# A change to a kernel

A Trainium2 kernel in raw Bass. Each change is traced through the code before it is run; then its result is given, and at the end why.

## The inputs

From the reference program:

~~~python
D_MODEL = 1024
BATCH = 1
SEQ = 512
DEPTH = 1
DEC_BATCH = 1
DEC_SEQ = 1024
PAST_LEN = 128
HEAD_DIM = 64
N_HEADS = D_MODEL // HEAD_DIM
A_HEADS = N_HEADS // 2
A_KV_HEADS = 2
A_GROUP = A_HEADS // A_KV_HEADS
A_RADIUS = 128
B_HEADS = N_HEADS - A_HEADS
B_DILATIONS = ((128, 1), (512, 4), (2048, 16))
A_WIDTH = A_HEADS * HEAD_DIM
A_KV_WIDTH = A_KV_HEADS * HEAD_DIM
B_WIDTH = B_HEADS * HEAD_DIM
MIX_WIDTH = A_WIDTH + B_WIDTH
IN_WIDTH = A_WIDTH + 2 * A_KV_WIDTH + 3 * B_WIDTH
N_EXPERTS = 16
N_GROUPS = 4
EXPERTS_PER_GROUP = N_EXPERTS // N_GROUPS
TOP_K = 2
D_EXPERT = 256
D_SHARED = 256
DEEPNORM_ALPHA = (2 * DEPTH) ** 0.25
DEEPNORM_BETA = (8 * DEPTH) ** -0.25
LN_EPS = 1e-5
RMS_EPS = 1e-6
kernel_name = "hybrid_bidir_window_dilated_moe_encoder"
_drawn_inputs = setup_inputs
def setup_inputs(seed: int = 0) -> dict:
    key = jax.random.key(seed)
    ks = jax.random.split(key, 22)
    nrm = jax.random.normal
    f32 = jnp.float32
    col_scale = jnp.concatenate([
        jnp.ones((A_WIDTH + A_KV_WIDTH,), f32),
        jnp.full((A_KV_WIDTH,), DEEPNORM_BETA, f32),
        jnp.ones((2 * B_WIDTH,), f32),
        jnp.full((B_WIDTH,), DEEPNORM_BETA, f32)])
    return {
        "x_prompt": nrm(ks[0], (BATCH, SEQ, D_MODEL), f32),
        "x_sample": nrm(ks[1], (DEC_BATCH, DEC_SEQ, D_MODEL), f32),
        "w_in": nrm(ks[2], (DEPTH, D_MODEL, IN_WIDTH), f32) * D_MODEL ** -0.5 * col_scale,
        "sink_a": nrm(ks[3], (DEPTH, A_HEADS), f32),
        "norm_a": 1.0 + 0.02 * nrm(ks[4], (DEPTH, A_WIDTH), f32),
        "norm_b": 1.0 + 0.02 * nrm(ks[5], (DEPTH, B_WIDTH), f32),
        "w_out": nrm(ks[6], (DEPTH, MIX_WIDTH, D_MODEL), f32) * MIX_WIDTH ** -0.5 * DEEPNORM_BETA,
        "ln1_g": 1.0 + 0.02 * nrm(ks[7], (DEPTH, D_MODEL), f32),
        "ln1_b": 0.02 * nrm(ks[8], (DEPTH, D_MODEL), f32),
        "w_router": nrm(ks[9], (D_MODEL, N_EXPERTS), f32) * D_MODEL ** -0.5,
        "router_bias": 0.01 * nrm(ks[10], (N_EXPERTS,), f32),
        "w_gate": nrm(ks[11], (DEPTH, N_EXPERTS, D_MODEL, D_EXPERT), f32) * D_MODEL ** -0.5,
        "w_up": nrm(ks[12], (DEPTH, N_EXPERTS, D_MODEL, D_EXPERT), f32) * D_MODEL ** -0.5,
        "w_down": nrm(ks[13], (DEPTH, N_EXPERTS, D_EXPERT, D_MODEL), f32) * D_EXPERT ** -0.5 * DEEPNORM_BETA,
        "ws_gate": nrm(ks[14], (DEPTH, D_MODEL, D_SHARED), f32) * D_MODEL ** -0.5,
        "ws_up": nrm(ks[15], (DEPTH, D_MODEL, D_SHARED), f32) * D_MODEL ** -0.5,
        "ws_down": nrm(ks[16], (DEPTH, D_SHARED, D_MODEL), f32) * D_SHARED ** -0.5 * DEEPNORM_BETA,
        "ln2_g": 1.0 + 0.02 * nrm(ks[17], (DEPTH, D_MODEL), f32),
        "ln2_b": 0.02 * nrm(ks[18], (DEPTH, D_MODEL), f32),
    }
def setup_inputs(seed=0):
    import zlib
    import numpy as np
    out = dict(_drawn_inputs(seed))
    spreads = {}
    factors = {}
    for name, (base, spread) in spreads.items():
        noise = np.random.default_rng([zlib.crc32(name.encode()), seed]).standard_normal(out[name].shape)
        drawn = base * np.exp(spread * noise) if base else spread * noise
        out[name] = __import__('jax').numpy.asarray(drawn.astype(out[name].dtype))
    for name, factor in factors.items():
        out[name] = (out[name] * factor).astype(out[name].dtype)
    return out
~~~

## The kernel

This version passes the check below. Parts that the changes do not touch are left out, as marked.

~~~python
import numpy as np
import concourse.bass as bass
from concourse import mybir
from contextlib import ExitStack
FP32 = mybir.dt.float32
FP32R = mybir.dt.float32r
I32 = mybir.dt.int32
U32 = mybir.dt.uint32
ALU = mybir.AluOpType
ACT = mybir.ActivationFunctionType
AX = mybir.AxisListType
P = 128
D = 1024
KD = D // P
SEQS = ((0, 512), (512, 1024))
TOKENS = 1536
TILES = TOKENS // P
GROUPS = TOKENS // 512
HD = 64
PAIRS = 4
OW = HD + 2
NE = 16
NGRP = 4
DE = 256
# ... lines 25 to 30 left out
SHARED_TILES = TOKENS // ST
SLOT_TILES = (2 * TOKENS + NE * (ST - 1)) // ST // 2 * 2 + 2
MIN_PAIRS = 2 * TOKENS // ST // 2
# ... lines 34 to 39 stand in the diff
    slopes = np.exp2(-8.0 * h / 16).astype(np.float32)
    p = np.arange(P)[:, None]
    hd8 = np.float32(8.0)
    def table(step, ok, slope, mult=None):
        t = -slope * np.abs(step).astype(np.float32)
        if mult is not None:
            t = t + np.log(np.maximum(mult, 1)).astype(np.float32)
# ... lines 47 to 51 left out
    tab_a = np.stack([np.stack([table(rel_a, np.abs(rel_a) <= A_RADIUS, slopes[0::2][i + 4 * half])
                                for half in range(2)], 1) for i in range(PAIRS)])
    tab_1 = np.stack([np.stack([table(rel_1, np.abs(rel_1) <= B_RADIUS, slopes[1::2][2 * i + half])
                                for half in range(2)], 1) for i in range(PAIRS)])
    tab_2 = np.stack([np.stack([table(4 * rel_2, mult2 > 0, slopes[1::2][2 * i + half], mult2)
# ... lines 57 to 65 left out
def encoder_layer(nc, x, w_in, sink, norm_a, norm_b, w_out, ln1_g, ln1_b, w_router, router_bias,
# ... lines 67 to 73 left out
    with ctx:
        def isb(name, *shape):
            return ctx.enter_context(nc.sbuf_tensor(name, list(shape), I32))
        def cut(tensor):
            at = [0]
            def take(*dims):
                n = int(np.prod(dims))
                v = tensor[:, at[0]:at[0] + n]
                at[0] += n
                assert at[0] <= tensor.shape[1], (tensor.name, at[0])
                if len(dims) == 2:
                    v = v.rearrange("p (a b) -> p a b", b=dims[1])
                if len(dims) == 3:
                    v = v.rearrange("p (a b c) -> p a b c", b=dims[1], c=dims[2])
                return v
            def move(word):
                at[0] = word
            return take, move
        keep = ctx.enter_context(nc.sbuf_tensor("keep", [P, 1088], FP32))
        take, _ = cut(keep)
# ... lines 94 to 98 left out
        w_rt = take(KD, NE)
        rbias = take(NE)
        nsink = take(8)
        gains = take(KD)
        minus_half = take(1)
# ... lines 104 to 109 left out
        rq_i = isb("rq_i", P, 2, TILES * 2)
        idtab = isb("idtab", P, COLS)
        ntil_i = isb("ntil_i", P, NE)
# ... lines 113 to 151 stand in the diff
            x1s = take(2, D)
            res = take(D)
            x1T = take(KD, P)
            odt = take(2, 3 * PAIRS * 2 * OW)
            om = take(2, D)
            xr = take(2, D)
# ... lines 158 to 168 left out
            oT_hi, oT_lo = split_pair(phase, "oT", 2 * D)
        GU = KD * 2 * DE
        d_work = ctx.enter_context(nc.sbuf_tensor("d_work", [P, RAW + TILES * D], FP32))
        take, _ = cut(d_work)
# ... lines 173 to 178 left out
        with ExitStack() as phase:
            r_work = phase.enter_context(nc.sbuf_tensor("r_work", [P, 2 * GU], FP32))
            take, _ = cut(r_work)
# ... lines 182 to 201 left out
        gu0 = split_pair(ctx, "w_gu0", GU)
        xg_hi, xg_lo = split_pair(ctx, "xgT", KD * 2 * P)
        wd_hi, wd_lo = split_pair(ctx, "w_dn", 2 * D)
        h_hi, h_lo = split_pair(ctx, "hT", 2 * 512)
        xg = ctx.enter_context(nc.sbuf_tensor("xg", [P, 2, D], FP32))
        gu1 = split_pair(ctx, "w_gu1", GU)
        w_gu = (gu0, gu1)
        take, move = cut(d_work)
        ob = take(2, D)
        ln2g = take(D)
        ln2b = take(D)
        zb = take(D)
# ... lines 214 to 229 stand in the diff
            hx_made h_hi h_lo dx_made y_read0 y_read1 y_st0 y_st1 y_all
            cum_need cum_made cum_read ej_ready id_need idm_made table_ready ids_col gathers_begun g_ld
            gcol_ready ln2_loaded z_var z_eps z_rstd fin_ready out_st0 out_st1""".split()
        names += [f"e_add{t}" for t in range(TILES)]
        S = {n: ctx.enter_context(nc.semaphore(n)) for n in names}
        block = ctx.enter_context(nc.Block())
        kinds = []
        for half in range(2):
            hp = slice(HD * half, HD * half + HD)
            for s0, L in SEQS:
                for j in range(L // P):
                    k0, k1 = max(0, P * (j - 1)), min(L, P * (j + 2))
                    off = k0 - P * (j - 1)
                    kinds.append((0, half, s0 // P + j, QA[hp, s0 + P * j:s0 + P * j + P],
                                  KA[hp, s0 + k0:s0 + k1], k1 - k0, tA[:, half, off:off + k1 - k0],
                                  [(P, Va[:, (s0 + k0) // P + c, hp]) for c in range((k1 - k0) // P)]))
        for half in range(2):
# ... lines 247 to 257 left out
        for half in range(2):
# ... lines 259 to 279 left out
        def pslot(n):
            return bank[6 + n % 2]
        @block.sync
        def _(sp):
# ... lines 284 to 286 left out
            od_t = o_d.rearrange("(t p) d -> t p d", p=P)
            w_cols = w_in.rearrange("(k p) c -> p k c", p=P)
# ... lines 289 to 306 stand in the diff
                    nb = L // P
                    mid = vb_d[s0 + 64:s0 + L - 64, cs].rearrange("(t p) c -> p t c", p=P)
# ... lines 309 to 312 left out
            def load_v2(i):
                cs = bass.ds(i * P, P)
# ... lines 315 to 320 left out
            def load_x(t, s):
                sp.wait_ge(S["xt_made"], t - 1)
                sp.dma_start(xin[:, s, :], x_t[t]).then_inc(x_ld[s], 16)
# ... lines 324 to 364 stand in the diff
              .then_inc(S["y_zeroed"], 16)
            def store_o(kind, i):
                c0 = (2 * PAIRS * kind) * OW
                sem = S[("oA_st", "o1_st", "o2_st")[kind]]
                cs = bass.ds(i * (2 * OW) + c0, 2 * OW)
                flat = ost[kind].rearrange("p t h e -> p t (h e)")
                if kind < 2:
                    sp.dma_start(o_d[:, cs].rearrange("(t p) e -> p t e", p=P), flat).then_inc(sem, 16)
                    return
                sp.dma_start(o_d[0:512, cs].rearrange("(s r) e -> s r e", r=4), flat[:, 0:4, :]).then_inc(sem, 16)
                for b in range(2):
                    sp.dma_start(o_d[512 + 512 * b:1024 + 512 * b, cs].rearrange("(s r) e -> s r e", r=4),
# ... lines 377 to 391 stand in the diff
                store_o(1, i)
                if not last:
                    load_v1(i + 1)
                    sp.wait_ge(S["biased"], i * UNITS + 72)
                    sp.dma_start(t2, tab_2[i + 1]).then_inc(S["t2_loaded"], 16)
# ... lines 397 to 400 left out
            with sp.Fori(0, PAIRS - 1) as i:
                pair(i, False)
            pair(PAIRS - 1, True)
            sp.wait_ge(S["oA_st"], 16 * PAIRS + 16)
            sp.wait_ge(S["o1_st"], 16 * PAIRS + 16)
            sp.wait_ge(S["o2_st"], 48 * PAIRS + 48)
            od_ld, xr_ld = (S["od_ld0"], S["od_ld1"]), (S["xr_ld0"], S["xr_ld1"])
            sp.wait_ge(S["o_ready"], 18 * PAIRS)
            sp.wait_ge(S["pT_ready"], UNITS * PAIRS)
# ... lines 410 to 418 left out
            def c_step(t, s, ok):
# ... lines 420 to 422 left out
                if ok(1):
                    if not isinstance(t, int) or t > 0:
                        sp.wait_ge(S["res_done"], t)
                    sp.dma_start(xr[:, 1 - s, :], x_t[t + 1]).then_inc(xr_ld[1 - s], 16)
            for t in range(2):
                c_step(t, t, lambda d: True)
                if t == 0:
                    sp.wait_ge(S["wo_lo"], KD)
# ... lines 431 to 438 left out
            for q in range(SHARED_TILES):
# ... lines 440 to 445 left out
                if q == 4:
                    sp.wait_ge(S["ej_ready"], 1)
                    sp.wait_ge(S["wg_lo"], KD)
                    first = sp.value_load(ej_i[0:1, 0:1], min_val=0, max_val=NE - 1)
# ... lines 450 to 465 left out
            sp.dma_start(ln2g, ln2_g.partition_broadcast(P)).then_inc(S["ln2_loaded"], 16)
            sp.dma_start(ln2b, ln2_b.partition_broadcast(P)).then_inc(S["ln2_loaded"], 16)
# ... lines 468 to 474 left out
        def _(pe):
            def transposes(src, banks, sem):
                for c in range(KD):
# ... lines 478 to 483 stand in the diff
                pe.wait_ge(x_ld[s], 16 * n)
# ... lines 485 to 499 stand in the diff
                xt(2 * i + 2, 0, i + 2)
                vproj(2 * i + 1, 1)
# ... lines 502 to 521 stand in the diff
                    pe.wait_ge(S["proj_ready"], 6 + i * 9)
                if u == 24:
                    pe.wait_ge(S["proj_ready"], 12 + i * 9)
                nc.tensor.matmul(bank[u % 2][:, 0:n], q, k, start=True, stop=True).then_inc(S["qk_made"], 1)
            def pT(u, i):
                kind, half, tile, q, k, n, tab, v = kinds[u]
                pe.wait_ge(S["exp_done"], i * UNITS + u + 1)
                at = [sum(r for r, _ in v[:c]) for c in range(len(v))]
# ... lines 530 to 534 left out
            def pv(u, i):
# ... lines 536 to 541 left out
                o = bank[4 + (u // 4) % 2][:, HD * (u % 4):HD * (u % 4) + HD]
                for c, (r, rows) in enumerate(v):
# ... lines 544 to 547 left out
            def pair(i, last):
                for g in range(UNITS):
# ... lines 550 to 553 left out
                    todo = [m for m in PLAN.get(g, []) if m[0] < 6 or not last]
                    for j, (n, k) in enumerate(todo):
# ... lines 556 to 565 stand in the diff
                        pT(0, i + 1)
                    pv(g, i)
# ... lines 568 to 570 left out
            with pe.Fori(0, PAIRS - 1) as i:
                pair(i, False)
            pair(PAIRS - 1, True)
# ... lines 574 to 583 stand in the diff
                    pe.wait_ge(S["wo_lo"], KD)
                else:
                    pe.wait_ge(S["res_done"], t)
                for k in range(KD):
                    for c in range(2):
                        a, b = s * D + k * P, k * D + 512 * c
                        last = three(bank[c][:], oT_hi[:, a:a + P], oT_lo[:, a:a + P],
                                     wo_hi[:, b:b + 512], wo_lo[:, b:b + 512], k == 0, k == KD - 1)
                last.then_inc(S["op_made"], 1)
            def x1t(t, s, first=False, banks=bank[2:4]):
                pe.wait_ge(S["x1_ready"], t + 1)
                if not first:
                    pe.wait_ge(S["x1T_ready"], t)
                transposes(x1s[:, s, :], banks, S["x1T_made"])
            def ot(t, s, first=False):
                pe.wait_ge(S["om_ready"], t + 1)
                if not first:
                    pe.wait_ge(S["oT_lo"], t)
# ... lines 602 to 642 left out
            def dgu(q, s, n):
# ... lines 644 to 648 left out
                else:
                    pe.wait_ge(S["res_done"], TILES)
                w_hi, w_lo = (whole(w, 2 * DE) for w in w_gu[1 if n < SHARED_TILES else s])
                x_hi, x_lo = whole(xg_hi, 2 * P), whole(xg_lo, 2 * P)
# ... lines 653 to 716 left out
            with pe.Fori(0, more) as i:
# ... lines 718 to 724 left out
        def _(act):
            def copy(o, i):
                return nc.scalar.activation(o, i, ACT.Copy)
            def two_banks(dst, banks, sem):
                copy(dst[:, 0:4, :], banks[0][:].rearrange("p (k c) -> p k c", c=P))
                copy(dst[:, 4:8, :], banks[1][:].rearrange("p (k c) -> p k c", c=P)).then_inc(sem, 1)
            vb_st = (S["vb_st0"], S["vb_st1"])
# ... lines 732 to 761 stand in the diff
                nc.scalar.activation(prob[:, u % 2, 0:n], prob[:, u % 2, 0:n], ACT.Exp, scale=-1.0,
                                     bias=ost[kind][:, tile, half, HD:HD + 1],
                                     accum_out=ost[kind][:, tile, half, HD + 1:HD + 2])\
                  .then_inc(S["exp_done"], 1)
            def results(q, i):
                kind, half, tile = kinds[4 * q][0:3]
                act.wait_ge(S["pv_made"], i * 18 + q + 1)
                copy(ost[kind][:, tile:tile + 4, half, 0:HD],
# ... lines 770 to 775 stand in the diff
                    if g + 2 < UNITS:
                        exps(g + 2, i)
# ... lines 778 to 783 left out
            with act.Fori(0, PAIRS - 1) as i:
                pair(i, False)
            pair(PAIRS - 1, True)
            act.wait_ge(S["o_ready"], 18 * PAIRS)
            act.wait_ge(S["oA_st"], 16 * PAIRS + 16)
            act.wait_ge(S["o1_st"], 16 * PAIRS + 16)
            act.wait_ge(S["o2_st"], 48 * PAIRS + 48)
# ... lines 791 to 801 left out
            def scaled(t, s):
# ... lines 803 to 806 left out
                last.then_inc(S["om_ready"], 1)
# ... lines 808 to 810 left out
            def high(dst, at, step, banks, sem):
# ... lines 812 to 814 left out
                copy(view[:, 4:8, :], banks[1][:].rearrange("p (k c) -> p k c", c=P)).then_inc(sem, 1)
            def oT_high(t, s):
                act.wait_ge(S["oT_made"], t + 1)
                high(oT_hi, s * D, P, bank[5:7], S["oT_hi"])
            def lg(t):
                act.wait_ge(S["lg_made"], t + 1)
                copy(logits[:, t, :], bank[4][:, 0:NE]).then_inc(S["lg_ready"], 1)
# ... lines 822 to 824 left out
            def store_x1(t, s):
                act.wait_ge(S["x1_ready"], t + 1)
                act.dma_start(x1_t[t], x1s[:, s, :]).then_inc(S["x1_st1" if s else "x1_st0"], 16)
# ... lines 828 to 843 left out
            def gu_high(n_k, k, w):
                nc.scalar.activation(w[0][:, bass.ds(k * 512, 512)], raw_gu.rearrange("p k f -> p (k f)")
                                     [:, bass.ds(k * 512, 512)], ACT.Copy).then_inc(S["wg_hi"], 1)
# ... lines 847 to 878 left out
            def dn_split(q, n, dst=wd_hi):
# ... lines 880 to 882 left out
                elif n == 0:
                    act.wait_ge(S["wd_ld"], 16)
                    act.wait_ge(S["op_made"], TILES)
# ... lines 886 to 889 left out
                for c in range(4):
                    copy(dst[:, 512 * c:512 * c + 512], flat[:, 512 * c:512 * c + 512]).then_inc(S["wd_hi"], 1)
# ... lines 892 to 907 left out
            def d_step(q, s, n, last=False):
# ... lines 909 to 932 left out
                copy(h_hi[:, s * 512:s * 512 + 512], hx[:, s, :]).then_inc(S["h_hi"], 1)
# ... lines 934 to 953 left out
            with act.Fori(0, more) as i:
# ... lines 955 to 962 left out
                act.wait_ge(S["y_st0" if half == 0 else "y_st1"], more * 32 + 80)
            act.sem_inc(S["y_all"], 1)
# ... lines 965 to 975 stand in the diff
                    dve.wait_ge(S[("ta_loaded", "t1_loaded", "t2_loaded")[kind]], i * 16 + 16)
                    first = (16, 16, 48)[kind]
                    dve.wait_ge(S[("oA_st", "o1_st", "o2_st")[kind]], i * first + first)
                dve.wait_ge(S["qk_made"], i * UNITS + u + 1)
                dve.sem_inc(S["units_begun"], 1)
                V.tensor_tensor_reduce(out=prob[:, u % 2, 0:n], in0=bank[u % 2][:, 0:n], in1=tab,
                                       scale=-(HD ** -0.5), scalar=BIG, op0=ALU.add, op1=ALU.min,
                                       accum_out=ost[kind][:, tile, half, HD:HD + 1]).then_inc(S["biased"], 1)
            def pT(u, i):
                kind, half, tile, q, k, n, tab, v = kinds[u]
                dve.wait_ge(S["pT_made"], i * UNITS + u + 1)
                if all(r == P for r, _ in v):
                    last = V.tensor_copy(probT[:, u % 2, 0:n], bank[2 + u % 2][:, 0:n])
                else:
                    for c, (r, _) in enumerate(v):
                        last = V.tensor_copy(probT[0:r, u % 2, P * c:P * c + P],
                                             bank[2 + u % 2][0:r, P * c:P * c + P])
# ... lines 993 to 998 stand in the diff
                        bias(g + 2 - UNITS, i + 1)
                    if g + 1 < UNITS:
# ... lines 1001 to 1006 left out
            with dve.Fori(0, PAIRS - 1) as i:
                pair(i, False)
            pair(PAIRS - 1, True)
            dve.wait_ge(S["wr_loaded"], 96)
            dve.wait_ge(S["o_ready"], 18 * PAIRS)
            dve.wait_ge(S["oA_st"], 16 * PAIRS + 16)
            dve.wait_ge(S["o1_st"], 16 * PAIRS + 16)
            dve.wait_ge(S["o2_st"], 48 * PAIRS + 48)
# ... lines 1015 to 1017 left out
            def low(dst, hi, at, step, banks, sem):
# ... lines 1019 to 1025 left out
                last.then_inc(sem, 1)
            def oT_low(t, s):
                dve.wait_ge(S["oT_hi"], t + 1)
                low(oT_lo, oT_hi, s * D, P, bank[5:7], S["oT_lo"])
            def residual(t, s, n):
                dve.drain()
                dve.wait_ge(S["op_made"], t + 1)
# ... lines 1033 to 1036 left out
                last.then_inc(S["res_done"], 1)
# ... lines 1038 to 1054 left out
            def merge_max(t, s, n):
# ... lines 1056 to 1062 left out
                V.tensor_tensor(mD[:, 3, :], mM[:, 0, :], nsink, ALU.subtract).then_inc(S["merge_need"], 1)
# ... lines 1064 to 1115 left out
            def gu_split(q, s, n):
                flat = raw_gu.rearrange("p k f -> p (k f)")
                w_hi, w_lo = w_gu[s]
# ... lines 1119 to 1137 left out
            def d_step(q, s, n, last=False):
# ... lines 1139 to 1151 left out
                V.tensor_tensor(hx[:, s, :], sg[:, s, :], bank[1][:], ALU.mult).then_inc(S["hx_made"], 1)
# ... lines 1153 to 1155 left out
                V.tensor_tensor(h_lo[:, s * 512:s * 512 + 512], hx[:, s, :],
                                plain(h_hi[:, s * 512:s * 512 + 512]), ALU.subtract).then_inc(S["h_lo"], 1)
# ... lines 1158 to 1186 left out
            def route_groups():
# ... lines 1188 to 1194 left out
                V.scalar_tensor_tensor(flat(msk[:, 0:TILES, :]).rearrange("p (n f) -> p n f", f=4),
                                       flat(grank).unsqueeze(2).to_broadcast([P, TILES * NGRP, 4]), 0.5,
                                       flat(rank).rearrange("p (n f) -> p n f", f=4),
                                       ALU.is_lt, ALU.mult).then_inc(S["cum_need"], 1)
# ... lines 1199 to 1289 left out
            def z_out(t, s):
# ... lines 1291 to 1294 left out
                V.scalar_tensor_tensor(zb, base[:, t, :], mv2[:, s, 0:1], ln2g, ALU.subtract, ALU.mult)
                dve.drain()
                V.scalar_tensor_tensor(ob[:, s, :], zb, rstd2[:, s, :], ln2b, ALU.mult, ALU.add)\
# ... lines 1298 to 1301 left out
                    z_stats(t + 1, (t + 1) % 2)
                z_out(t, t % 2)
# ... lines 1304 to 1326 stand in the diff
                G.tensor_tensor(dst, src, eps.to_broadcast([P, dst.shape[1]]), ALU.add)
                pool.drain()
                return G.tensor_tensor(dst, dst, minus_half.to_broadcast([P, dst.shape[1]]), ALU.pow)
            def c_step(t, s, ok, k=None):
# ... lines 1331 to 1336 left out
                if k is not None:
                    pool.wait_ge(S["wg_hi"], k + 1)
                    w = bass.ds(k * 512, 512)
                    G.tensor_tensor(gu1[1][:, w], raw_gu.rearrange("p k f -> p (k f)")[:, w],
                                    plain(gu1[0][:, w]), ALU.subtract).then_inc(S["wg_lo"], 1)
# ... lines 1342 to 1351 left out
            def gather(q, s):
                pool.wait_ge(S["xgT_made"], q * 2)
                G.tensor_copy(idc[:], idtab[:, bass.ds((q - SHARED_TILES) * 2, 2)]).then_inc(S["ids_col"], 1)
# ... lines 1355 to 1360 left out
            def weights(q):
                pool.wait_ge(S["y_read1"], q)
                G.tensor_copy(gcol, gtab[:, bass.ds((q - SHARED_TILES) * 2, 2)]).then_inc(S["gcol_ready"], 1)
# ... lines 1364 to 1380 left out
            def z_rsqrt(t, s):
                pool.wait_ge(S["z_var"], t + 1)
                G.tensor_tensor(rstd2[:, s, :], mv2[:, s, 1:2], eps_ln, ALU.add).then_inc(S["z_eps"], 1)
                pool.wait_ge(S["z_eps"], t + 1)
                G.tensor_tensor(rstd2[:, s, :], rstd2[:, s, :], minus_half, ALU.pow).then_inc(S["z_rstd"], 1)
# ... lines 1386 to 1416 left out
~~~

## The check

Each version is built for the chip and then run in the instruction-level simulator with its race detector on. The run must end, and the outputs must be finite and agree with the reference within bounds. A version can fail by a data race, a semaphore race, a deadlock, NaN or inf, wrong values, a read of memory that it has not written, or a refusal by the build. The simulator fills memory that was never written with NaN and refuses most reads of bytes that still belong to an earlier tile.

## Change 1, to the kernel above

~~~diff
--- before.py
+++ after.py
@@ -34,6 +34,8 @@
 COLS = SLOT_TILES * 2
 QA0, KA0, VA0, QB0, KB0, VB0 = 0, 512, 640, 768, 1280, 1792
 UNITS = 72
+SPLITS = (8, 24, 46)
+WO_UNIT = 40
 BIG = 3.0e38
 def constants():
     h = np.arange(1, 17, dtype=np.float32)
@@ -113,39 +115,48 @@
         ej_i = isb("ej_i", P, SLOT_TILES)
         more_i = isb("more_i", P, 2)
         idc = isb("idc", P, 2)
+        def split_pair(stack, name, words):
+            return [stack.enter_context(nc.sbuf_tensor(name + part, [P, words], FP32R))
+                    for part in ("_hi", "_lo")]
+        def whole(t, w):
+            return t[:].rearrange("p (k c) -> p k c", c=w)
+        def plain(a):
+            return a.bitcast(FP32)
         RAW = 2 * D + KD * D
         with ExitStack() as phase:
-            ab = phase.enter_context(nc.sbuf_tensor("ab", [P, 45456], FP32))
-            take, move = cut(ab)
-            w_v = take(KD, 640)
-            xin = take(2, D)
-            xts = take(2, KD, P)
-            vst = take(2, 512)
-            move(RAW)
-            xT = take(KD, TOKENS)
-            Va = take(TILES, P)
+            xT_hi, xT_lo = split_pair(phase, "xT", KD * TOKENS)
+            Va_t = phase.enter_context(nc.sbuf_tensor("Va", [P, TILES * P], FP32))
+            Va, = cut(Va_t)[0](TILES, P),
+            with ExitStack() as part:
+                wv_hi, wv_lo = split_pair(part, "w_v", KD * 640)
+                xs_hi, xs_lo = split_pair(part, "xs", 2 * D)
+                a_work = part.enter_context(nc.sbuf_tensor("a_work", [P, 3 * D + KD * 640], FP32))
+                take, _ = cut(a_work)
+                xin = take(2, D)
+                vst = take(2, 512)
+                raw_v = take(KD, 640)
+            b_work = phase.enter_context(nc.sbuf_tensor("b_work", [P, 18320], FP32))
+            take, _ = cut(b_work)
             V1 = take(14, P)
             ost = [take(TILES, 2, OW)]
             V2 = take(TILES, P)
             ost += [take(TILES, 2, OW) for _ in range(2)]
             QA, KA, QB, KB = (take(TOKENS) for _ in range(4))
-            wqa, wqb, wkb = (take(KD, P) for _ in range(3))
             tA = take(2, 384)
             t1 = take(2, 256)
             t2 = take(2, 384)
             prob = take(2, 384)
             probT = take(2, 384)
             zeros = take(512)
-            wka = ost[0].rearrange("p a b c -> p (a b c)")[:, 0:1024].rearrange("p (k c) -> p k c", c=P)
+            w_qa, w_qb, w_kb = (split_pair(phase, n, D) for n in ("w_qa", "w_qb", "w_kb"))
+            raw_w_t = phase.enter_context(nc.sbuf_tensor("raw_w", [P, D], FP32))
+            raw_w = raw_w_t[:].rearrange("p (k c) -> p k c", c=P)
         with ExitStack() as phase:
             c_raw = phase.enter_context(nc.sbuf_tensor("c_raw", [P, RAW], FP32))
             take, _ = cut(c_raw)
             ln1g = take(D)
             ln1b = take(D)
             raw_o = take(KD, D)
-            def split_pair(stack, name, words):
-                return [stack.enter_context(nc.sbuf_tensor(name + part, [P, words], FP32R))
-                        for part in ("_hi", "_lo")]
             wo_hi, wo_lo = split_pair(phase, "w_o", KD * D)
             c_work = phase.enter_context(nc.sbuf_tensor("c_work", [P, 12288], FP32))
             take, _ = cut(c_work)
@@ -214,16 +225,12 @@
         bst2 = take(2, 2, 6)
         mv2 = take(2, 2)
         rstd2 = take(2, 1)
-        def whole(t, w):
-            return t[:].rearrange("p (k c) -> p k c", c=w)
-        def plain(a):
-            return a.bitcast(FP32)
         bank = [ctx.enter_context(nc.psum_tensor(f"bank{b}", [P, 512], FP32)) for b in range(8)]
-        names = """c_loaded wv_loaded wk_loaded wa_loaded wb_loaded x_ld0 x_ld1 xt_made xts_ready
-            xT_ready v_made v_ready vb_st0 vb_st1 proj_made proj_ready ta_loaded t1_loaded t2_loaded
+        names = """c_loaded x_ld0 x_ld1 xt_made xts_ready
+            v_made v_ready vb_st0 vb_st1 proj_made proj_ready ta_loaded t1_loaded t2_loaded
             v1_loaded v2_loaded qk_made biased exp_done pT_made pT_ready pv_made o_ready units_begun
             oA_st o1_st o2_st wo_loaded wr_loaded ones_ready y_zeroed
-            wo_lo od_ld0 od_ld1 xr_ld0 xr_ld1 x1_st0 x1_st1 op_made res_done oT_made oT_hi oT_lo om_ready
+            wv_ld0 wv_ld1 wo_scaled wo_hi wo_lo wraw_ld wq_hi wq_lo wv_hi wv_made xs_hi od_ld0 od_ld1 xr_ld0 xr_ld1 x1_st0 x1_st1 op_made res_done oT_made oT_hi oT_lo om_ready
             merge_need merge_exp merged squares rms_rstd ln_var ln_rstd x1_ready x1T_made x1T_ready
             lg_made lg_ready lgexp_done
             rows_ld base_set wg_ld wd_ld wg_hi wg_lo wd_hi wd_lo xgT_made xg_hi xg_lo gx_made sg_ready
@@ -289,18 +296,24 @@
             x_ld, vb_st = (S["x_ld0"], S["x_ld1"]), (S["vb_st0"], S["vb_st1"])
             sp.dma_start(xin[:, 0, :], x_t[0]).then_inc(x_ld[0], 16)
             sp.dma_start(cst, const).then_inc(S["c_loaded"], 16)
-            sp.dma_start(w_v[:, :, 0:512], w_cols[:, :, VB0:VB0 + 512]).then_inc(S["wv_loaded"], 16)
-            sp.dma_start(w_v[:, :, 512:640], w_cols[:, :, VA0:VA0 + P]).then_inc(S["wv_loaded"], 16)
+            for h in range(2):
+                sp.dma_start(raw_v[:, 4 * h:4 * h + 4, 0:512], w_cols[:, 4 * h:4 * h + 4, VB0:VB0 + 512])\
+                  .then_inc(S[f"wv_ld{h}"], 16)
+                sp.dma_start(raw_v[:, 4 * h:4 * h + 4, 512:640], w_cols[:, 4 * h:4 * h + 4, VA0:VA0 + P])\
+                  .then_inc(S[f"wv_ld{h}"], 16)
             sp.dma_start(xin[:, 1, :], x_t[1]).then_inc(x_ld[1], 16)
-            sp.dma_start(wka, w_cols[:, :, KA0:KA0 + P]).then_inc(S["wk_loaded"], 16)
-            def load_wqa(i):
-                for half in range(2):
-                    sp.dma_start(wqa[:, :, HD * half:HD * half + HD],
-                                 w_cols[:, :, bass.ds(QA0 + 256 * half + i * HD, HD)])\
-                      .then_inc(S["wa_loaded"], 16)
-            def load_wb(i):
-                sp.dma_start(wqb, w_cols[:, :, bass.ds(QB0 + i * P, P)]).then_inc(S["wb_loaded"], 16)
-                sp.dma_start(wkb, w_cols[:, :, bass.ds(KB0 + i * P, P)]).then_inc(S["wb_loaded"], 16)
+            def load_w(n, first, second, wait=True):
+                if wait:
+                    sp.wait_ge(S["wq_lo"], n * 2)
+                for half, c in enumerate((first, second)):
+                    sp.dma_start(raw_w[:, :, HD * half:HD * half + HD], w_cols[:, :, bass.ds(c, HD)])\
+                      .then_inc(S["wraw_ld"], 16)
+            def load_qa(i):
+                load_w(3 * i + 1, QA0 + i * HD, QA0 + 256 + i * HD)
+            def load_qb(i):
+                load_w(3 * i + 2, QB0 + i * P, QB0 + HD + i * P)
+            def load_kb(i):
+                load_w(3 * i + 3, KB0 + i * P, KB0 + HD + i * P)
             def load_v1(i):
                 cs = bass.ds(i * P, P)
                 for s0, L, vt in ((0, 512, 0), (512, 1024, 5)):
@@ -324,41 +337,35 @@
             def store_v(t, s):
                 sp.wait_ge(S["v_ready"], t + 1)
                 sp.dma_start(vb_t[t], vst[:, s, :]).then_inc(vb_st[s], 16)
-            load_wqa(0)
-            load_wb(0)
+            load_w(0, KA0, KA0 + HD, wait=False)
             with sp.Fori(0, TILES // 2 - 1) as i:
                 for s in range(2):
                     load_x(2 * i + 2 + s, s)
                     store_v(2 * i + s, s)
+            load_qa(0)
             for s in range(2):
                 store_v(TILES - 2 + s, s)
+            for s in range(2):
+                sp.wait_ge(vb_st[s], 16 * (TILES // 2) + 16)
+            sp.wait_ge(S["xt_made"], TILES)
             sp.dma_start(tA, tab_a[0]).then_inc(S["ta_loaded"], 16)
+            load_qb(0)
             sp.dma_start(t1, tab_1[0]).then_inc(S["t1_loaded"], 16)
             sp.dma_start(t2, tab_2[0]).then_inc(S["t2_loaded"], 16)
-            for s in range(2):
-                sp.wait_ge(vb_st[s], 16 * (TILES // 2) + 16)
             load_v1(0)
             load_v2(0)
-            sp.wait_ge(S["xT_ready"], TILES)
-            sp.wait_ge(S["v_made"], TILES)
-            for c, part in enumerate((w_out[0:256], w_out[256:512])):
-                sp.dma_start(raw_o[HD * c:HD * c + HD, 0:4, :], part.rearrange("(i p) n -> p i n", p=HD))\
-                  .then_inc(S["wo_loaded"], 16)
-            sp.dma_start(raw_o[:, 4:8, :], w_out[512:1024].rearrange("(k p) n -> p k n", p=P))\
-              .then_inc(S["wo_loaded"], 16)
+            load_kb(0)
+            sp.dma_start(w_rt, w_router.rearrange("(k p) e -> p k e", p=P)).then_inc(S["wr_loaded"], 16)
+            sp.dma_start(rbias, router_bias.partition_broadcast(P)).then_inc(S["wr_loaded"], 16)
+            for c in range(2):
+                sp.dma_start(nsink[:, c:8:2], sink[4 * c:4 * c + 4].partition_broadcast(P),
+                             allow_slow_non_contiguous=True).then_inc(S["wr_loaded"], 16)
             for c in range(2):
                 sp.dma_start(gains[HD * c:HD * c + HD, 0:4],
                              norm_a[256 * c:256 * c + 256].rearrange("(i p) -> p i", p=HD),
                              allow_slow_non_contiguous=True).then_inc(S["wo_loaded"], 16)
             sp.dma_start(gains[:, 4:8], norm_b.rearrange("(k p) -> p k", p=P),
                          allow_slow_non_contiguous=True).then_inc(S["wo_loaded"], 16)
-            sp.dma_start(w_rt, w_router.rearrange("(k p) e -> p k e", p=P)).then_inc(S["wr_loaded"], 16)
-            sp.dma_start(ln1g, ln1_g.partition_broadcast(P)).then_inc(S["wr_loaded"], 16)
-            sp.dma_start(ln1b, ln1_b.partition_broadcast(P)).then_inc(S["wr_loaded"], 16)
-            sp.dma_start(rbias, router_bias.partition_broadcast(P)).then_inc(S["wr_loaded"], 16)
-            for c in range(2):
-                sp.dma_start(nsink[:, c:8:2], sink[4 * c:4 * c + 4].partition_broadcast(P),
-                             allow_slow_non_contiguous=True).then_inc(S["wr_loaded"], 16)
             sp.wait_ge(S["ones_ready"], 1)
             sp.dma_start(y_d[2 * TOKENS:, :].rearrange("(p a) (h d) -> p (a h) d", p=P, d=512),
                          zeros.unsqueeze(1).to_broadcast([P, 2 * (SLOT_TILES * ST - 2 * TOKENS) // P, 512]))\
@@ -377,15 +384,23 @@
                                  flat[:, 4 + b:12:2, :]).then_inc(sem, 16)
             def pair(i, last):
                 if not last:
-                    sp.wait_ge(S["proj_made"], 6 + i * 9)
-                    load_wqa(i + 1)
-                    sp.wait_ge(S["proj_made"], 12 + i * 9)
-                    load_wb(i + 1)
+                    load_qa(i + 1)
+                    load_qb(i + 1)
                     sp.wait_ge(S["biased"], i * UNITS + 24)
                     sp.dma_start(tA, tab_a[i + 1]).then_inc(S["ta_loaded"], 16)
+                else:
+                    sp.wait_ge(S["proj_made"], 12 + i * 9)
+                    for c, part in enumerate((w_out[0:256], w_out[256:512])):
+                        sp.dma_start(raw_o[HD * c:HD * c + HD, 0:4, :],
+                                     part.rearrange("(i p) n -> p i n", p=HD)).then_inc(S["wo_loaded"], 16)
+                    sp.dma_start(raw_o[:, 4:8, :], w_out[512:1024].rearrange("(k p) n -> p k n", p=P))\
+                      .then_inc(S["wo_loaded"], 16)
+                    sp.dma_start(ln1g, ln1_g.partition_broadcast(P)).then_inc(S["wr_loaded"], 16)
+                    sp.dma_start(ln1b, ln1_b.partition_broadcast(P)).then_inc(S["wr_loaded"], 16)
                 sp.wait_ge(S["o_ready"], i * 18 + 6)
                 store_o(0, i)
                 if not last:
+                    load_kb(i + 1)
                     sp.wait_ge(S["biased"], i * UNITS + 48)
                     sp.dma_start(t1, tab_1[i + 1]).then_inc(S["t1_loaded"], 16)
                 sp.wait_ge(S["o_ready"], i * 18 + 12)
@@ -478,6 +493,10 @@
                     last = nc.tensor.transpose(banks[c // 4][:, P * (c % 4):P * (c % 4) + P],
                                                src[:, P * c:P * c + P], ident)
                 last.then_inc(sem, 1)
+            def three(o, w_hi, w_lo, x_hi, x_lo, first, last):
+                nc.tensor.matmul(o, w_hi, x_hi, start=first, stop=False)
+                nc.tensor.matmul(o, w_hi, x_lo, start=False, stop=False)
+                return nc.tensor.matmul(o, w_lo, x_hi, start=False, stop=last)
             x_ld = (S["x_ld0"], S["x_ld1"])
             pe.wait_ge(S["c_loaded"], 16)
             def xt(t, s, n):
@@ -485,15 +504,14 @@
                 transposes(xin[:, s, :], bank[2 * s:2 * s + 2], S["xt_made"])
             def vproj(t, s):
                 pe.wait_ge(S["xts_ready"], t + 1)
-                for k in range(KD):
-                    nc.tensor.matmul(bank[4 + s][:], xts[:, s, k, :], w_v[:, k, 0:512],
-                                     start=k == 0, stop=k == KD - 1)
-                for k in range(KD):
-                    last = nc.tensor.matmul(bank[6 + s][:, 0:P], xts[:, s, k, :], w_v[:, k, 512:640],
-                                            start=k == 0, stop=k == KD - 1)
+                for o, c0, c1 in ((bank[4 + s][:, 0:384], 0, 384), (bank[6 + s][:, 0:256], 384, 640)):
+                    for k in range(KD):
+                        a = s * D + k * P
+                        last = three(o, xs_hi[:, a:a + P], xs_lo[:, a:a + P], whole(wv_hi, 640)[:, k, c0:c1],
+                                     whole(wv_lo, 640)[:, k, c0:c1], k == 0, k == KD - 1)
                 last.then_inc(S["v_made"], 1)
             xt(0, 0, 1)
-            pe.wait_ge(S["wv_loaded"], 32)
+            pe.wait_ge(S["wv_made"], KD)
             with pe.Fori(0, TILES // 2 - 1) as i:
                 xt(2 * i + 1, 1, i + 1)
                 vproj(2 * i, 0)
@@ -502,20 +520,21 @@
             xt(TILES - 1, 1, TILES // 2)
             vproj(TILES - 2, 0)
             vproj(TILES - 1, 1)
-            def proj(w, g, k, n, sem=None):
-                last = nc.tensor.matmul(pslot(n)[:], w[:, k, :], xT[:, k, 512 * g:512 * g + 512],
-                                        start=k == 0, stop=k == KD - 1)
+            def proj(w, g, k, n):
+                last = three(pslot(n)[:], w[0][:, k * P:k * P + P], w[1][:, k * P:k * P + P],
+                             whole(xT_hi, TOKENS)[:, k, 512 * g:512 * g + 512],
+                             whole(xT_lo, TOKENS)[:, k, 512 * g:512 * g + 512], k == 0, k == KD - 1)
                 if k == KD - 1:
                     last.then_inc(S["proj_made"], 1)
-            pe.wait_ge(S["xT_ready"], TILES)
+            pe.wait_ge(S["xts_ready"], TILES)
             pe.wait_ge(S["v_ready"], TILES)
-            pe.wait_ge(S["wk_loaded"], 16)
-            pe.wait_ge(S["wa_loaded"], 32)
             for n in range(6):
+                if n % 3 == 0:
+                    pe.wait_ge(S["wq_lo"], 2 + 2 * n // 3)
                 if n >= 2:
                     pe.wait_ge(S["proj_ready"], n - 1)
                 for k in range(KD):
-                    proj(wka if n < 3 else wqa, n % 3, k, n)
+                    proj(w_qb if n < 3 else w_qa, n % 3, k, n)
             def qk(u, i):
                 kind, half, tile, q, k, n, tab, v = kinds[u]
                 if u == 0:
@@ -556,10 +575,10 @@
                         if k == 0:
                             pe.wait_ge(S["proj_ready"], i * 9 + (6 if n == 0 else 5 + n))
                             if n == 0:
-                                pe.wait_ge(S["wb_loaded"], (i + 1) * 32)
+                                pe.wait_ge(S["wq_lo"], i * 6 + 8)
                             if n == 6:
-                                pe.wait_ge(S["wa_loaded"], (i + 2) * 32)
-                        proj((wqb, wkb, wqa)[n // 3], n % 3, k, n)
+                                pe.wait_ge(S["wq_lo"], i * 6 + 10)
+                        proj((w_qb, w_kb, w_qa)[n // 3], n % 3, k, n)
                     if g + 1 < UNITS:
                         pT(g + 1, i)
                     elif not last:
@@ -574,10 +593,6 @@
             pe.wait_ge(S["o_ready"], 18 * PAIRS)
             pe.wait_ge(S["pT_ready"], UNITS * PAIRS)
             pe.wait_ge(S["wr_loaded"], 96)
-            def three(o, w_hi, w_lo, x_hi, x_lo, first, last):
-                nc.tensor.matmul(o, w_hi, x_hi, start=first, stop=False)
-                nc.tensor.matmul(o, w_hi, x_lo, start=False, stop=False)
-                return nc.tensor.matmul(o, w_lo, x_hi, start=False, stop=last)
             def op(t, s, first=False):
                 pe.wait_ge(S["oT_lo"], t + 1)
                 if first:
@@ -732,30 +747,50 @@
             for n, c in (("vb_st0", 16), ("vb_st1", 16), ("oA_st", 16), ("o1_st", 16), ("o2_st", 48),
                          ("y_st0", 16), ("y_st1", 16)):
                 act.sem_inc(S[n], c)
-            def xt(t, s, first=False):
+            def xt(t, s):
                 act.wait_ge(S["xt_made"], t + 1)
-                if not first:
-                    act.wait_ge(S["xT_ready"], t)
-                two_banks(xts[:, s], bank[2 * s:2 * s + 2], S["xts_ready"])
+                for dst, sem in ((whole(xT_hi, TOKENS)[:, :, bass.ds(t * P, P)], None),
+                                 (whole(xs_hi, P)[:, KD * s:KD * s + KD, :], S["xs_hi"])):
+                    copy(dst[:, 0:4, :], bank[2 * s][:].rearrange("p (k c) -> p k c", c=P))
+                    last = copy(dst[:, 4:8, :], bank[2 * s + 1][:].rearrange("p (k c) -> p k c", c=P))
+                last.then_inc(S["xs_hi"], 1)
             def vproj(t, s, n):
                 act.wait_ge(S["v_made"], t + 1)
                 act.wait_ge(vb_st[s], n * 16 + 16)
-                copy(vst[:, s, :], bank[4 + s][:])
-                copy(Va[:, t, :], bank[6 + s][:, 0:P]).then_inc(S["v_ready"], 1)
-            xt(0, 0, True)
+                copy(vst[:, s, 0:384], bank[4 + s][:, 0:384])
+                copy(vst[:, s, 384:512], bank[6 + s][:, 0:P])
+                copy(Va[:, t, :], bank[6 + s][:, P:2 * P]).then_inc(S["v_ready"], 1)
+            def w_split(n, w, free=None):
+                act.wait_ge(S["wraw_ld"], n * 32 + 32)
+                if free is not None:
+                    act.wait_ge(S["proj_made"], free)
+                for c in range(2):
+                    copy(w[0][:, 512 * c:512 * c + 512], raw_w_t[:, 512 * c:512 * c + 512])\
+                      .then_inc(S["wq_hi"], 1)
+            for k in range(KD):
+                act.wait_ge(S[f"wv_ld{k // 4}"], 32)
+                copy(wv_hi[:, 640 * k:640 * k + 640], raw_v[:, k, :]).then_inc(S["wv_hi"], 1)
+                if k == 0:
+                    xt(0, 0)
             with act.Fori(0, TILES // 2 - 1) as i:
                 xt(2 * i + 1, 1)
                 vproj(2 * i, 0, i)
                 xt(2 * i + 2, 0)
                 vproj(2 * i + 1, 1, i)
             xt(TILES - 1, 1)
+            w_split(0, w_qb)
             vproj(TILES - 2, 0, TILES // 2 - 1)
+            w_split(1, w_qa)
             vproj(TILES - 1, 1, TILES // 2 - 1)
             def proj(dst, g, n, count):
                 act.wait_ge(S["proj_made"], count)
                 copy(dst[:, 512 * g:512 * g + 512], pslot(n)[:]).then_inc(S["proj_ready"], 1)
             for n in range(6):
                 proj(KA if n < 3 else QA, n % 3, n, n + 1)
+                if n == 2:
+                    w_split(2, w_qb, 3)
+                if n == 3:
+                    w_split(3, w_kb)
             def exps(u, i):
                 kind, half, tile, q, k, n, tab, v = kinds[u]
                 act.wait_ge(S["biased"], i * UNITS + u + 1)
@@ -770,6 +805,13 @@
                      bank[4 + q % 2][:, 0:4 * HD].rearrange("p (t e) -> p t e", e=HD)).then_inc(S["o_ready"], 1)
             def pair(i, last):
                 for g in range(UNITS):
+                    if not last and g in SPLITS:
+                        m = SPLITS.index(g)
+                        w_split(3 * i + (4 + m), (w_qa, w_qb, w_kb)[m], i * 9 + (6, 9, 12)[m])
+                    if last and g >= WO_UNIT and (g - WO_UNIT) % 4 == 0:
+                        k = (g - WO_UNIT) // 4
+                        act.wait_ge(S["wo_scaled"], k + 1)
+                        copy(wo_hi[:, k * D:k * D + D], raw_o[:, k, :]).then_inc(S["wo_hi"], 1)
                     for n in range(9):
                         if GROUP_END[n] == g - 1 and (n < 6 or not last):
                             proj((QB, KB, QA)[n // 3], n % 3, n, i * 9 + n + 7)
@@ -965,11 +1007,41 @@
         @block.vector
         def _(dve):
             V = nc.vector
-            V.memset(zeros, 0.0)
             V.memset(ones, 1.0)
             V.memset(eps_ln, LN_EPS)
             V.memset(eps_rms, RMS_EPS)
-            V.memset(minus_half, -0.5).then_inc(S["ones_ready"], 1)
+            V.memset(minus_half, -0.5)
+            def xt(t, s):
+                dve.wait_ge(S["xs_hi"], t + 1)
+                hi = plain(whole(xs_hi, P)[:, KD * s:KD * s + KD, :])
+                for dst in (whole(xT_lo, TOKENS)[:, :, bass.ds(t * P, P)],
+                            whole(xs_lo, P)[:, KD * s:KD * s + KD, :]):
+                    for c in range(2):
+                        last = V.tensor_tensor(dst[:, 4 * c:4 * c + 4, :],
+                                               bank[2 * s + c][:].rearrange("p (k c) -> p k c", c=P),
+                                               hi[:, 4 * c:4 * c + 4, :], ALU.subtract)
+                last.then_inc(S["xts_ready"], 1)
+            def w_split(n, w):
+                for c in range(2):
+                    dve.wait_ge(S["wq_hi"], n * 2 + (c + 1))
+                    V.tensor_tensor(w[1][:, 512 * c:512 * c + 512], raw_w_t[:, 512 * c:512 * c + 512],
+                                    plain(w[0][:, 512 * c:512 * c + 512]), ALU.subtract).then_inc(S["wq_lo"], 1)
+            for k in range(KD):
+                dve.wait_ge(S["wv_hi"], k + 1)
+                V.tensor_tensor(wv_lo[:, 640 * k:640 * k + 640], raw_v[:, k, :],
+                                plain(wv_hi[:, 640 * k:640 * k + 640]), ALU.subtract).then_inc(S["wv_made"], 1)
+                if k == 0:
+                    xt(0, 0)
+            dve.drain()
+            V.memset(zeros, 0.0).then_inc(S["ones_ready"], 1)
+            with dve.Fori(0, TILES // 2 - 1) as i:
+                xt(2 * i + 1, 1)
+                xt(2 * i + 2, 0)
+            xt(TILES - 1, 1)
+            w_split(0, w_qb)
+            w_split(1, w_qa)
+            w_split(2, w_qb)
+            w_split(3, w_kb)
             def bias(u, i):
                 kind, half, tile, q, k, n, tab, v = kinds[u]
                 if u % 24 == 0:
@@ -993,6 +1065,9 @@
                 last.then_inc(S["pT_ready"], 1)
             def pair(i, last):
                 for g in range(UNITS):
+                    if not last and g in SPLITS:
+                        m = SPLITS.index(g)
+                        w_split(3 * i + (4 + m), (w_qa, w_qb, w_kb)[m])
                     if g + 2 < UNITS:
                         bias(g + 2, i)
                     elif not last:
@@ -1304,23 +1379,15 @@
         @block.gpsimd
         def _(pool):
             G = nc.gpsimd
-            with pool.Fori(0, TILES // 2) as i:
-                for s in range(2):
-                    t = 2 * i + s
-                    pool.wait_ge(S["xts_ready"], t + 1)
-                    G.tensor_copy(xT[:, :, bass.ds(t * P, P)], xts[:, s]).then_inc(S["xT_ready"], 1)
             pool.wait_ge(S["wo_loaded"], 96)
             for k in range(KD):
-                G.tensor_scalar(raw_o[:, k, :], raw_o[:, k, :], gains[:, k:k + 1], None, ALU.mult)
-            pool.drain()
-            pool.wait_ge(S["proj_made"], 6 + 9 * (PAIRS - 1) + 6)
-            for k in range(KD):
-                G.tensor_copy(wo_hi[:, k * D:k * D + D], raw_o[:, k, :])
-            pool.drain()
+                G.tensor_scalar(raw_o[:, k, :], raw_o[:, k, :], gains[:, k:k + 1], None, ALU.mult)\
+                 .then_inc(S["wo_scaled"], 1)
             pool.wait_ge(S["pv_made"], 18 * (PAIRS - 1) + 12)
             pool.wait_ge(S["oA_st"], 16 * PAIRS + 16)
             for k in range(KD):
                 w = slice(k * D, k * D + D)
+                pool.wait_ge(S["wo_hi"], k + 1)
                 G.tensor_tensor(wo_lo[:, w], raw_o[:, k, :], plain(wo_hi[:, w]), ALU.subtract)\
                  .then_inc(S["wo_lo"], 1)
             def rsqrt(dst, src, eps):
~~~

### Trace

1. The diff, hunk by hunk.
 - Constants: `SPLITS = (8, 24, 46)`, `WO_UNIT = 40`.
 - SBUF: `ab` becomes `xT_hi/lo`, `Va`, an inner `part` (`w_v`, `xs`, `a_work`), `b_work`, three weight pairs and `raw_w`.
 - Helpers move up. Names `wv_ld0/1`, `wo_scaled`, `wo_hi`, `wraw_ld`, `wq_hi/lo`, `wv_hi`, `wv_made`, `xs_hi` appear; `xT_ready` and the old load names go.
 - SP: V weights in halves; `load_w` through one raw buffer; `raw_o`, `ln1g`, `ln1b` load in the last pair.
 - PE: `three` for V (banks 4+s, 6+s) and for projections (banks 6, 7).
 - ACT: high parts, `w_split`, `wo_hi`. DVE: low parts, late `zeros`. Pool: only scaling and `wo_lo`.

2. Space, bytes per partition. xT 98304, Va 6144, so the shared area begins at A = 104448. `b_work` fields: 1792+1584+1536+3168+6144+768+512+768+768+768+512 = 18320 words, exactly its width, 73280 B. Weight pairs 24576, `raw_w` 4096. Sum 206400. `part` is 40960+16384+32768 = 90112, less than what follows it. `keep` adds 4352. With ST = 256 (six shared tiles of 1536 tokens), the printed int tensors add 192+224+64+112+8+8 = 608. Total 211360 against about 212,800 usable; the SBUF page of the Trainium skill gives about 208 KiB after the scratch. Lines 104 to 109 are unseen, with about 1,450 B left for them. Nothing printed exceeds the limit.

3. Overlays from A. `part`: wv_hi 0, wv_lo 20480, xs_hi 40960, xs_lo 49152, xin 57344, vst 65536, raw_v 69632 to 90112. Later: tA 56896, t1 59968, t2 62016, prob 65088, probT 68160, zeros 71232 to 73280, w_qa 73280, w_qb 81472, w_kb 89664, raw_w 97856. `load_w(0, ..., wait=False)` writes raw_w, which lies beyond raw_v, so it is free.

4. Does `zeros` overwrite live raw_v (k = 0, 1)? DVE has waited `wv_hi` 8, so ACT's reads are complete, and `dve.drain()` follows its own reads. Closed; SP reads zeros only after `ones_ready` 1.

5. Tile loop, t = 0. ACT copies weight k = 0, then both high parts, and `xs_hi` becomes 1. The increment is outside the `for`, so it is one per tile. DVE waits 1, subtracts from banks 0 and 1, and `xts_ready` becomes 1. ACT has finished those banks before DVE reads them. PE waits `wv_made` 8, and `vproj(0)` waits `xts_ready` 1.

6. With ACT's `xT_ready` wait removed, can ACT overwrite xs_hi[0] at t = 2 while `vproj(0)` reads it? PE issues `xt(2)` after `vproj(0)`, and matmuls complete in program order, so `xt_made` 3 covers that read. `vproj(0)` also waited for DVE's tile 0. For t = 3, `xt(3)` follows `vproj(1)`. At the end, `xt(11)` follows `vproj(9)`. The same waits protect banks 0 to 3. Bank 4 at t = 2: PE needs `xts_ready` 3, behind ACT's `xt(2)`, which follows ACT's `vproj(0)` reads.

7. V columns: 0:384 in bank 4+s, 384:640 in 6+s, each below 512 fp32. ACT puts bank 6+s 0:128 in vst 384:512 and 128:256 in Va. Correct split.

8. End of the loop: is there a cycle? SP has loaded x 11 and stored 9, then `load_qa(0)` waits `wq_lo` 2. ACT runs `xt(11)`, then `w_split(0, w_qb)` with `wraw_ld` 32; DVE gives `wq_lo` 2. ACT's `vproj(10)` does not need the new load; `w_split(1)` waits 64, which SP issues before `store_v(10)`. No cycle. w_qb lands on raw_v, whose readers ended before `wv_made` 8, which ACT sees through `v_made`.

9. tA covers the tail of xs_lo and xin. SP first waits `v_ready` 12, both `vb_st` at 6*16+16 = 112, and `xt_made` 12. prob covers xin and vst; DVE waits `ta_loaded`, issued after those waits. V1 and V2 cover wv_hi, ended by `v_ready` 12. KA and QA cover wv_lo and xs_hi; PE's V work precedes `proj_made` 1.

10. First projections: n = 0 waits `wq_lo` 2, n = 3 waits 2+6//3 = 4. They use w_qb holding KA columns, then w_qa. `w_split(2, w_qb, 3)` waits three projections. SP's `load_qb` waits 4 and `load_kb` waits 6, so raw_w has one load in flight; `wraw_ld` 96 and 128 are full totals. Two DMAs share that semaphore, but only their full sum is awaited, as the DMA page of the Trainium skill demands.

11. Pair i = 0: PE needs `wq_lo` 8 (splits 0 to 3). Load 4 waits 8, load 5 waits 10, load 6 waits 12. ACT splits 4, 5, 6 at g = 8, 24, 46 with `proj_made` 6, 9, 12: w_qa's last KA/QA-stage use, QB done, KB done. PE's n = 6 needs 10, from split 4. Could g = 24 block? `qk(24)` needs `proj_ready` 12, so QB and KB finish around there; the PLAN table itself is unseen. `load_kb` sits behind `o_ready` 6, from units up to 23, long before 46. DVE splits before `bias(g+2)`, while ACT has only needed bias up to g+1. Middle, i = 1: PE waits 14 = seven splits. Last, i = 3: 26 = thirteen splits, the last made in i = 2.

12. Last pair: raw_o, ln1g and ln1b overwrite xT_hi. SP waits `proj_made` 39 = 6+27+6, every projection. Counts: `wo_loaded` 3 gains + 3 weights = 96; `wr_loaded` 4 + 2 = 96. Both match their waits.

13. wo_hi occupies 40960 to 73728, all xT. ACT writes at g = 40, 44, ..., 68, k = 0 to 7, behind `wo_scaled`, which follows the 39. wo_lo occupies 73728 to 106496, reaching Va and the first 2048 B of V1. Pool waits `pv_made` 66, all kinds 0 and 1. Its raw_o read follows its own write through `wo_scaled`, ACT, `wo_hi` k+1. SP's loads need nothing from ACT at g = 40, so no cycle.

14. Later tensors: gu1 ends at 204800, over w_kb and raw_w; their readers finish before the end-of-pairs `o_ready` 72. The zeroing DMA's wait on `y_zeroed` is in left-out lines. Operands: ACT and DVE read PSUM and write SBUF fp32r, Pool touches only SBUF. Dropping lo*lo leaves a small error.

15. Weighing: no fault found. The riskiest new access is the reuse of xT_hi by `raw_o`, closed by `sp.wait_ge(S["proj_made"], 12 + i * 9)`, followed by the tight SBUF sum with its unseen lines. The forecast is that the version passes.

Verdict before the run: it passes the check (chance of passing: 85 in 100).

### Result

The version passed the check.

## Why change 1 passed

A near version failed with a semaphore race:

~~~text
SemaphoreRace: Activation (I-5113) waits for semaphore $101 wv_loaded >= 32, which can be met by SP (I-54) (incremented it to 16), SP (I-55) (incremented it to 32) and also by SP (I-56) (incremented it to 48), SP (I-57) (incremented it to 64): on hardware the wait may pass after either.
~~~

From that version to this one:

~~~diff
--- before.py
+++ after.py
@@ -227,9 +227,9 @@
         rstd2 = take(2, 1)
         bank = [ctx.enter_context(nc.psum_tensor(f"bank{b}", [P, 512], FP32)) for b in range(8)]
-        names = """c_loaded wv_loaded x_ld0 x_ld1 xt_made xts_ready
+        names = """c_loaded x_ld0 x_ld1 xt_made xts_ready
             v_made v_ready vb_st0 vb_st1 proj_made proj_ready ta_loaded t1_loaded t2_loaded
             v1_loaded v2_loaded qk_made biased exp_done pT_made pT_ready pv_made o_ready units_begun
             oA_st o1_st o2_st wo_loaded wr_loaded ones_ready y_zeroed
-            wo_scaled wo_hi wo_lo wraw_ld wq_hi wq_lo wv_hi wv_made xs_hi od_ld0 od_ld1 xr_ld0 xr_ld1 x1_st0 x1_st1 op_made res_done oT_made oT_hi oT_lo om_ready
+            wv_ld0 wv_ld1 wo_scaled wo_hi wo_lo wraw_ld wq_hi wq_lo wv_hi wv_made xs_hi od_ld0 od_ld1 xr_ld0 xr_ld1 x1_st0 x1_st1 op_made res_done oT_made oT_hi oT_lo om_ready
             merge_need merge_exp merged squares rms_rstd ln_var ln_rstd x1_ready x1T_made x1T_ready
             lg_made lg_ready lgexp_done
@@ -299,7 +299,7 @@
             for h in range(2):
                 sp.dma_start(raw_v[:, 4 * h:4 * h + 4, 0:512], w_cols[:, 4 * h:4 * h + 4, VB0:VB0 + 512])\
-                  .then_inc(S["wv_loaded"], 16)
+                  .then_inc(S[f"wv_ld{h}"], 16)
                 sp.dma_start(raw_v[:, 4 * h:4 * h + 4, 512:640], w_cols[:, 4 * h:4 * h + 4, VA0:VA0 + P])\
-                  .then_inc(S["wv_loaded"], 16)
+                  .then_inc(S[f"wv_ld{h}"], 16)
             sp.dma_start(xin[:, 1, :], x_t[1]).then_inc(x_ld[1], 16)
             def load_w(n, first, second, wait=True):
@@ -343,7 +343,7 @@
                     load_x(2 * i + 2 + s, s)
                     store_v(2 * i + s, s)
+            load_qa(0)
             for s in range(2):
                 store_v(TILES - 2 + s, s)
-            load_qa(0)
             for s in range(2):
                 sp.wait_ge(vb_st[s], 16 * (TILES // 2) + 16)
@@ -769,5 +769,5 @@
                       .then_inc(S["wq_hi"], 1)
             for k in range(KD):
-                act.wait_ge(S["wv_loaded"], 32 * (k // 4 + 1))
+                act.wait_ge(S[f"wv_ld{k // 4}"], 32)
                 copy(wv_hi[:, 640 * k:640 * k + 640], raw_v[:, k, :]).then_inc(S["wv_hi"], 1)
                 if k == 0:
~~~

The likeliest place to break was the V weight load, now four DMAs in two halves that ACT starts to split before all have landed. Each half counts on its own semaphore: `.then_inc(S[f"wv_ld{h}"], 16)` twice gives 32, and `act.wait_ge(S[f"wv_ld{k // 4}"], 32)` is the full total of exactly the two DMAs that fill rows 4h to 4h+3 of `raw_v`.

The near version put all four on `wv_loaded` and waited `32 * (k // 4 + 1)`. At k = 0 to 3 it waits for 32 of an eventual 64. The message says that I-54 and I-55, or also I-56 and I-57, can meet it. The rule comes from the message, and the Trainium skill's DMA page agrees: engines finish independently, so part of a later DMA's count can fill in for an earlier one, and half 0 could be read stale. The diff also moves `load_qa(0)` ahead of the last two `store_v` calls. The message does not concern that line, but by the printed code the old place closes a cycle: ACT's `w_split(1, w_qa)` waits for that load before it gives `v_ready` 12, and SP waits for `v_ready` 12 before it issues the load. The kernel before the change waited for the whole 32 of its two loads, so no partial total arose.

`wraw_ld` is still shared, but `sp.wait_ge(S["wq_lo"], n * 2)` holds each new pair of loads until the previous one is split, so `n * 32 + 32` is always everything issued so far. The reuse of `xT_hi` by `raw_o` is held by `sp.wait_ge(S["proj_made"], 12 + i * 9)`, which is 39 at i = 3, all projections.

On a chip. No chip run of this version is shown, and a pass in the simulator leaves that open.

The trace in hindsight. The forecast was right. Steps 6, 8, 12 and 13 carried it: xs reuse, the order at the loop's end, and the totals 39, 96 and 96 all recount. The gap is the V load. Step 1 lists `wv_ld0/1`, but step 5 goes straight to "ACT copies weight k = 0" without testing its wait of 32, the place where the near version failed. Step 10 made exactly that test for `wraw_ld`. Step 2 inferred ST = 256 and could not see lines 104 to 109; the pass settles that the space suffices. Step 11 left PLAN unseen; the pass settles that no deadlock arises there in the simulator.

To carry over. When a load is cut into parts so that its consumer can start after the first, check that each wait asks for the full total of every DMA on that semaphore that is ordered neither after the wait nor after the DMAs it counts. A wait for part of the total needs a semaphore per part, or a wait that holds back the later DMAs.
